# A change to a kernel

A Trainium2 kernel in raw Bass. Each change is traced through the code before it is run; then its result is given, and at the end why.

## The inputs

From the reference program:

~~~python
D_MODEL = 1024
BATCH = 1
SEQ = 512
DEPTH = 2
GRID_W = 64
CTX_LEN = 256
N_EVEN = (DEPTH + 1) // 2
N_ODD = DEPTH // 2
RNN_WIDTH = D_MODEL // 2
LRU_HEADS = 8
LRU_HEAD_DIM = RNN_WIDTH // LRU_HEADS
LRU_CONV = 4
LRU_C = 8.0
LRU_A_MIN = 0.9
LRU_A_MAX = 0.999
HYENA_WIDTH = D_MODEL // 2
HYENA_ORDER = 2
HYENA_SHORT_CONV = 3
FILTER_EMB = 33
FILTER_HIDDEN = 64
HYENA_DECAY_TARGET = 1e-2
HYENA_FAST_PCT = 0.3
HYENA_SLOW_PCT = 1.5
HYENA_SHIFT = 0.05
IN_WIDTH = 2 * RNN_WIDTH + (HYENA_ORDER + 1) * HYENA_WIDTH
CONF_KERNEL = 31
N_EXPERTS = 16
EC_CAPACITY = 2
EXPERT_FF = 1024
N_MOD = 6
EPS = 1e-6
DEPTH_2 = 1
N_MIXERS = 4
MIX_WIDTH = 256
HEAD_DIM = 64
N_HEADS = 4
NORM_EPS = 1e-6
NEG_INF = -1e30
GDN_CONV = 4
GDN_CHUNK = 64
SG_CHUNK = 128
SG_GROUPS = 4
SG_GROUP_DIM = MIX_WIDTH // SG_GROUPS
RWKV_DECAY_RANK = 64
RWKV_A_RANK = 64
RWKV_GN_EPS = 64e-5
RW_WIDTH = 3 * MIX_WIDTH + RWKV_DECAY_RANK + RWKV_A_RANK
NSA_KV_DIM = HEAD_DIM
NSA_CMP_LEN = 32
NSA_SEL_BLOCK = 64
def setup_inputs(seed=0):
    out = dict(first_inputs(seed))
    for name, value in second_inputs(seed + 1).items():
        if name != "x":
            out[name + "_2"] = value
    return out
def setup_inputs(seed=0):
    import zlib
    import numpy as np
    out = dict(_drawn_inputs(seed))
    spreads = {}
    factors = {'conv_a_b': 2.772,
     'lru_br': 51.932,
     'lru_bi': 27.395,
     'conv_b_b': 6.671,
     'filt_freq': 2.904,
     'cf_b1': 8.0,
     'cf_dw_b': 7.293,
     'cf_ln_b': 8.0,
     'cf_b2': 8.0,
     'sg_ln_gain_2': 4.685,
     'sg_ln_bias_2': 32.819,
     'sg_b_s_2': 3.004,
     'rw_w_up_2': 3.293,
     'rw_a0_2': 5.545,
     'rw_k_k_2': 136.26,
     'rw_k_a_2': 3.283,
     'rw_gn_bias_2': 8.0,
     'nsa_cmp_pos_2': 4.99,
     'gdn_norm_2': 2.736,
     'rw_gn_gain_2': 2.978}
    for name, (base, spread) in spreads.items():
        noise = np.random.default_rng([zlib.crc32(name.encode()), seed]).standard_normal(out[name].shape)
        drawn = base * np.exp(spread * noise) if base else spread * noise
        out[name] = jnp.asarray(drawn.astype(out[name].dtype))
    for name, factor in factors.items():
        out[name] = (out[name] * factor).astype(out[name].dtype)
    return out
~~~

## The kernel

This version passes the check below. Parts that the changes do not touch are left out, as marked.

~~~python
import math
import numpy as np
import concourse.bass as bass
from concourse import mybir
F32 = mybir.dt.float32
ALU = mybir.AluOpType
ACT = mybir.ActivationFunctionType
AXX = mybir.AxisListType.X
P = 128
T = 512
D = 1024
KD = D // P
NT = T // P
TC = 256
NE = 16
NPAIR = NE // 2
CAP = 2 * T // NE
FF = 1024
RW = 512
KR = RW // P
HD = 64
CH = 64
NCH = T // CH
LRU_C = 8.0
EPS = 1e-6
GRID_W = 64
CF_K = 31
NMOD = 6
FEMB, FHID = 33, 64
BIG = 1e30
NCMP = T // 16 - 1
SLOPES = [2.0 ** (-8.0 * (h + 1) / 4) for h in range(4)]
NRING = 12
LEVELS = 6
HALVES = [slice(0, 64), slice(64, 128)]
QKV, GZ, SU, SV, SZ, RK, RZ, NQ, NKV, NZ, NPROJ = 0, 6, 8, 10, 12, 14, 21, 23, 25, 28, 30
VEC = [("norm1_g", 16), ("norm2_g", 16), ("b_mod", 96), ("conv_a_w", 16), ("conv_a_b", 4),
       ("lru_br", 8), ("lru_bi", 8), ("lru_lam", 8), ("conv_b_w", 36), ("conv_b_b", 12),
       ("filt_bias", 8), ("cf_b1", 16), ("cf_dw_w", CF_K * 8), ("cf_dw_b", 8), ("cf_ln_g", 8),
       ("cf_ln_b", 8), ("cf_b2", 8), ("final_g", 8), ("norm_gain_2", 8), ("gdn_conv_2", 24),
       ("sg_ln_gain_2", 2), ("sg_ln_bias_2", 2), ("rw_mu_2", 7), ("rw_w0_2", 2), ("rw_a0_2", 2),
       ("rw_k_k_2", 2), ("rw_k_a_2", 2), ("rw_r_k_2", 2), ("rw_gn_gain_2", 2), ("rw_gn_bias_2", 2),
       ("final_gain_2", 8), ("c", 8), ("c_ctx", 8),
       ("gdn_norm_2", 1), ("filt_b1", 1), ("filt_b2", 1), ("filt_freq0", 1), ("filt_freq1", 1),
       ("gdn_a_log_2", 1), ("gdn_dt_bias_2", 1)]
VOFF, _n = {}, 0
for _name, _w in VEC:
    VOFF[_name] = _n
    _n += _w
NVEC = _n
CONST = [("ident", 128), ("ones", 128), ("blk1", 128), ("i64", 64), ("strict", 64), ("incl", 64),
         ("level", LEVELS * 64), ("reset", 512), ("sela", 256), ("selb", 256),
         ("iota", 128), ("dist", 512), ("distw", 384), ("cdist", 4 * 32), ("cmask", 4 * 32),
         ("tril", 128), ("pi", 1), ("sign", 128), ("signs", 1), ("strip", 4)]
COFF, _n = {}, 0
for _name, _w in CONST:
    COFF[_name] = _n
    _n += _w
NCONST = _n
def shape_constants():
    c = np.zeros((P, NCONST), np.float32)
    p = np.arange(P)[:, None]
    def put(name, a):
        c[:a.shape[0], COFF[name]:COFF[name] + a.shape[1]] = a
    t64 = np.arange(64)[None, :]
    put("ident", np.eye(P))
    put("ones", np.ones((P, P)))
    put("blk1", (p // 64 == np.arange(P)[None, :] // 64) * 1.0)
    put("i64", (p % 64 == t64) * 1.0)
    put("strict", (p % 64 < t64) * 1.0)
    put("incl", (p % 64 <= t64) * 1.0)
    put("level", np.concatenate([((t64 // b) % 2 == 1) * ((p % 64) // b == t64 // b - 1) * 1.0
                                 for b in (1 << i for i in range(LEVELS))], 1))
    put("reset", np.tile((np.arange(T) % CH != 0)[None, :] * 1.0, (P, 1)))
    sel = np.zeros((4, 2, P))
    for h in range(4):
# ... lines 77 to 83 stand in the diff
    m = np.arange(384)[None, :]
    d = p + 256 - m
    put("distw", np.where((d >= 0) & (d < 256), d, BIG))
    cd, cm = np.zeros((P, 4, 32)), np.zeros((P, 4, 32))
    for q in range(4):
        d = (128 * q + p) - (16 * np.arange(32)[None, :] + 31)
        cm[:, q] = (d >= 0) & (np.arange(32)[None, :] < NCMP)
        cd[:, q] = d * cm[:, q]
    put("cdist", cd.reshape(P, -1))
    put("cmask", cm.reshape(P, -1))
    put("tril", (p <= np.arange(P)[None, :]) * 1.0)
    put("pi", np.full((P, 1), math.pi))
    put("sign", (-1.0) ** np.arange(P)[None, :])
    put("signs", (-1.0) ** p)
    put("strip", (p == 32 * np.arange(4)[None, :]) * 1.0)
    return c
def dft_constants():
    half = T // 2
    bins = np.r_[0:T:2, 1:T:2]
    t = np.arange(half)
    ang = 2 * np.pi * np.outer(half - 0.5 - t, bins) / (2 * T)
    fwd = np.concatenate([np.cos(ang), np.sin(ang)], 1)
    fwd[:, T] = np.sin(np.pi * (half - 0.5 - t))
    inv = fwd.T / T
    inv[0] /= 2
    inv[T] /= 2
    fwd = fwd.reshape(2, P, 2 * T).transpose(1, 0, 2).reshape(P, -1)
    inv = inv.reshape(2 * NT, P, half).transpose(1, 0, 2).reshape(P, -1)
    ang = 2 * np.pi * np.outer(t, bins) / (2 * T)
    folded = np.concatenate([np.cos(ang), -np.sin(ang)], 1)
    folded[0, T + half:] = -np.sin(np.pi * bins[half:] / 2)
    folded = folded.reshape(2, P, 2 * T).transpose(1, 0, 2).reshape(P, -1)
    tt = np.linspace(0.0, 1.0, T)[:, None]
    bands = (FEMB - 1) // 2
    w = (2.0 * math.pi / T) * np.arange(T)[:, None]
    f = np.linspace(1e-4, bands - 1, bands)[None, :]
    z = np.concatenate([tt, np.cos(f * w), -np.sin(f * w)], -1)
    deltas = np.abs(np.linspace(math.log(1e-2) / 1.5, math.log(1e-2) / 0.3, RW))
    win = np.exp(-tt * deltas[None, :]) + 0.05
    win = np.concatenate([win[:half], win[half:half + 1], win[:half:-1]], 0)
    win = win.reshape(NT, P, RW).transpose(1, 0, 2).reshape(P, -1)
    return [np.ascontiguousarray(a.astype(np.float32)) for a in (fwd, inv, folded, z.T, win)]
class Kernel:
    def __init__(self, nc, a, known):
        self.nc, self.a, self.known, self.counted = nc, a, known, {}
        self.sems, self.count = {}, {}
        sb = lambda name, shape: nc.alloc_sbuf_tensor(name, shape, F32)
        self.V = sb("vecs", [P, NVEC])
        self.C = sb("consts", [P, NCONST])
        self.X = sb("residual", [P, KD, T])
        self.H = sb("normed", [P, KD, T])
        self.R = sb("rms", [P, T])
        self.SQ = sb("squares", [P, 2, T])
        self.W = sb("wring", [P, 2, KD, P])
        self.MOD = sb("mods", [P, 2, 48, 2])
        self.SM = sb("small", [P, 64])
        self.mrow = sb("mod_rows", [P, 512])
        self.RT = self.mrow[:, :].rearrange("p (i t) -> p i t", t=P)
        self.RS = [self.R, self.SQ[:, 0, :]]
        self.GA = sb("gains", [P, 5, 8])
        self.LW = sb("lru_state", [P, 2, 4])
        self.SPL = sb("lru_rate", [P, 3, 8])
        self.bank = [nc.alloc_psum_tensor(f"bank{i}", [P, 512], F32) for i in range(8)]
        self.base = -(-nc.sbuf_base // 32) * 32
    def sem(self, name):
        if name not in self.sems:
            self.sems[name] = self.nc.alloc_semaphore(name)
            self.count[name] = 0
        return self.sems[name]
    def up(self, sem, name=None, step=1):
        s = self.sem(sem)
        self.count[sem] += step
        if name is not None:
            assert name not in self.counted, name
            self.counted[name] = (sem, self.count[sem])
        return s, step
    def at(self, name):
        sem, value = self.known[name] if self.known else ("vector", 1)
        return self.sem(sem), value
    def vec(self, ins, name=None):
        ins.then_inc(*self.up("vector", name))
        self.nc.vector.wait_ge(self.sems["vector"], self.count["vector"])
    def act(self, ins, name=None):
        ins.then_inc(*self.up("scalar", name))
        self.nc.scalar.wait_ge(self.sems["scalar"], self.count["scalar"])
    def mm(self, out, lhsT, rhs, start=True, stop=True):
        return self.nc.tensor.matmul(out, lhsT, rhs, start=start, stop=stop, skip_group_check=True)
    def turn(self, out, in_, n=P):
        return self.nc.tensor.transpose(out, in_, self.con("ident", 0, n, 0, n))
# ... lines 173 to 215 left out
        ins = k.mm(k.bank[b][32 * g:32 * g + 32, 0:P], k.con("ones", 0, 32), src[:, g * P:(g + 1) * P], c == 0, c == kd - 1)
# ... lines 217 to 244 left out
        k.vec(v.scalar_tensor_tensor(out=dst(c), in0=src(c), scalar=k.GA[:, slot, c:c + 1], in1=k.bank[b][:, :],
                                     op0=ALU.mult, op1=ALU.mult), f"{name}.scaled{c}")
# ... lines 247 to 317 left out
def softplus_vector(k, name, x, tmp, tmp2, tmp3):
    v = k.nc.vector
    v.wait_ge(*k.at(f"{name}.exp"))
# ... lines 321 to 326 left out
        k.vec(v.scalar_tensor_tensor(out=tmp3, in0=tmp3, scalar=1.0 / d, in1=tmp2, op0=ALU.add, op1=ALU.mult))
    k.vec(v.scalar_tensor_tensor(out=tmp, in0=tmp3, scalar=1.0, in1=tmp, op0=ALU.add, op1=ALU.mult))
    k.vec(v.tensor_scalar(x, x, 0.0, None, ALU.max))
    k.vec(v.scalar_tensor_tensor(out=x, in0=tmp, scalar=2.0, in1=x, op0=ALU.mult, op1=ALU.add), f"{name}.softplus")
def softplus_scalar(k, name, x, tmp):
# ... lines 332 to 334 left out
    k.act(s.activation(tmp, tmp, ACT.Exp, scale=-1.0), f"{name}.exp")
# ... lines 336 to 344 left out
def adaln_tensor(k, wm, cs, layer):
    t, bank, slots = k.nc.tensor, k.bank, wm.shape[1]
    for n in range(24):
# ... lines 348 to 354 left out
        if c == KD - 1:
            t.wait_ge(*k.at("consts"))
            t.wait_ge(*k.at(f"ad{layer}.rows{i}"))
            for j in range(4):
                ins = k.turn(bank[5][:, j * P:(j + 1) * P], k.mrow[:, j * P:(j + 1) * P])
# ... lines 360 to 362 left out
    v, bank = k.nc.vector, k.bank
# ... lines 364 to 388 left out
        self.both = at.sb("filt_both", [FHID + 1, RW])
# ... lines 390 to 394 left out
        at = Place(k.nc, k.base)
# ... lines 396 to 430 left out
    t, bank = k.nc.tensor, k.bank
# ... lines 432 to 448 left out
def taps_tensor(k, f, o):
    t, bank = k.nc.tensor, k.bank
    for n in range(2):
# ... lines 452 to 459 left out
        for q, left in enumerate((f.hid[:, 1, cols], f.back[:, cols])):
            k.mm(bank[q][:, :], left, f.both[:, :])
            ins = k.mm(bank[2 + q][:, :], left, f.w3[:, 2 * o + 1, :])
# ... lines 463 to 465 left out
    t, bank = k.nc.tensor, k.bank
# ... lines 467 to 490 left out
    k.vec(v.scalar_tensor_tensor(out=dst, in0=q, scalar=-c1, in1=dst, op0=ALU.mult, op1=ALU.add))
    k.vec(v.scalar_tensor_tensor(out=dst, in0=q, scalar=-(2 * math.pi - c1), in1=dst, op0=ALU.mult, op1=ALU.add))
    k.vec(v.tensor_scalar(dst, dst, 3.1415925, -3.1415925, ALU.min, ALU.max), name)
def spectrum_vector(k, m, f):
    v, bank = k.nc.vector, k.bank
# ... lines 496 to 515 left out
    for c in range(KD):
        scaled_vector(k, "mc", c, m.xc[:, c, :], 1, m.rc[:, :], m.xc[:, c, :])
        scaled_vector(k, "mx", c, k.X[:, c, :], 0, k.R[:, :], k.H[:, c, :])
# ... lines 519 to 527 left out
    v, bank, q, parts = k.nc.vector, k.bank, f.q, f.parts
# ... lines 529 to 546 left out
    k.vec(k.nc.vector.scalar_tensor_tensor(out=dst, in0=src, scalar=k.GA[:, slot, c:c + 1], in1=r, op0=ALU.mult, op1=ALU.mult),
          f"{name}.scaled{c}")
def spectrum_scalar(k, m, f):
# ... lines 550 to 561 left out
    for j in range(9):
        kept_scalar(k, m, 0, j)
        if j < KD:
            s.wait_ge(*k.at(f"mc.scaled{j}"))
            k.act(s.activation(m.xc[:, j, :], m.xc[:, j, :], ACT.Identity, bias=k.MOD[:, 0, j, 1:2]), f"mc.shifted{j}")
            s.wait_ge(*k.at(f"mx.scaled{j}"))
            k.act(s.activation(k.H[:, j, :], k.H[:, j, :], ACT.Identity, bias=k.MOD[:, 0, j, 0:1]), f"mx.shifted{j}")
# ... lines 569 to 586 left out
def block_tensor(k, n, b, last=None):
# ... lines 588 to 591 left out
    for c in range(KD):
        ins = k.mm(k.bank[b][:, :], k.W[:, n % 2, c, :], k.H[:, c, :], c == 0, c == KD - 1)
# ... lines 594 to 600 left out
        ins = k.mm(k.bank[6][:, 0:TC], k.W[:, n % 2, c, :], m.xc[:, c, :], c == 0, c == KD - 1)
# ... lines 602 to 608 left out
    t, bank = k.nc.tensor, k.bank
# ... lines 610 to 616 left out
def unit_scalar(k, m, u):
    s, bank = k.nc.scalar, k.bank
# ... lines 619 to 626 left out
    for d in range(2):
        j = d * KR + c
        k.act(s.activation(q[:, d, 0, :], tmp[:, d, :], ACT.Tanh, scale=k.SPL[:, 1, j:j + 1]))
        k.act(s.activation(tmp[:, d, :], tmp[:, d, :], ACT.Exp, scale=k.SPL[:, 2, j:j + 1]))
# ... lines 631 to 637 left out
    k.vec(v.scalar_tensor_tensor(out=s, in0=a, scalar=1.0, in1=s, op0=ALU.add, op1=ALU.mult))
    k.vec(v.scalar_tensor_tensor(out=h, in0=a, scalar=1.0, in1=h, op0=ALU.add, op1=ALU.mult))
# ... lines 640 to 656 left out
def hyena_turn_tensor(k, m, o):
    t, bank = k.nc.tensor, k.bank
    for c in range(KR):
# ... lines 660 to 662 left out
        for q in range(2):
            for n in range(2):
                ins = k.turn(bank[2 * q + n][:, c * P:(c + 1) * P], m.xz[o][:, c, q, n * P:(n + 1) * P])
# ... lines 666 to 672 left out
    t, bank = k.nc.tensor, k.bank
# ... lines 674 to 684 left out
    v, bank, kf, sd = k.nc.vector, k.bank, m.kf, m.sd
# ... lines 686 to 698 left out
    t, bank = k.nc.tensor, k.bank
# ... lines 700 to 712 left out
    k.vec(v.scalar_tensor_tensor(out=front, in0=front, scalar=bias, in1=b[:, 0:TC], op0=ALU.mult, op1=ALU.add))
    k.vec(v.scalar_tensor_tensor(out=back, in0=back, scalar=bias, in1=b[:, 0:TC], op0=ALU.mult, op1=ALU.add))
# ... lines 715 to 726 left out
        ins = k.mm(k.bank[4 + i % 4][:, :], out_weights(k, m, i % 3)[:, c, :], m.pr[:, 4 + c, :], c == 0, c == KD - 1)
    return ins
def out_tensor(k, m):
# ... lines 730 to 735 left out
    for i in range(KD):
# ... lines 737 to 742 left out
        if i:
            strips_tensor(k, "e0.n", i - 1, KD, k.H[:, i - 1, :], 3)
    strips_tensor(k, "e0.n", KD - 1, KD, k.H[:, KD - 1, :], 3)
# ... lines 746 to 750 left out
        k.vec(v.scalar_tensor_tensor(out=k.X[:, i, :], in0=k.bank[4 + i % 4][:, :], scalar=k.MOD[:, 0, 16 + i, 0:1],
                                     in1=k.X[:, i, :], op0=ALU.mult, op1=ALU.add), f"wo.out{i}")
def mixer0_sync(k, m):
# ... lines 754 to 759 left out
    p.wait_ge(*k.at(f"mx.scaled{KD - 1}"))
# ... lines 761 to 771 left out
def mixer0_tensor(k, m):
# ... lines 773 to 775 left out
    t.wait_ge(*k.at(f"mx.shifted{KD - 1}"))
# ... lines 777 to 832 left out
    for c in range(KR):
        hyena_out_vector(k, m, 0, c)
        folded_vector(k, m, 1, c)
    all_steps(rows)
    hyena_products_vector(k, m, 1)
    for c in range(KR):
        gated_vector(k, m, c)
    for c in range(KR):
        hyena_out_vector(k, m, 1, c)
    out_vector(k, m)
    fence(k, "layer0", "vector")
def gated_vector(k, m, c):
    k.nc.vector.wait_ge(*k.at(f"in{16 + c}.out"))
    k.vec(k.nc.vector.tensor_tensor(m.pr[:, KR + c, :], m.pr[:, KR + c, :], m.pr[:, c, :], ALU.mult), f"ya{c}")
def mixer0_scalar(k, m):
    s = k.nc.scalar
    filter_loads(k, m)
    s.wait_ge(*k.at("vecs"))
    s.wait_ge(*k.at("cond.clear"))
    k.act(s.activation(m.cs[:, :, 0], k.vector_of("c", 0, 8), ACT.Silu))
    k.act(s.activation(m.cs[:, :, 1], k.vector_of("c_ctx", 0, 8), ACT.Silu), "cond")
    softplus_scalar(k, "rate", k.SPL[:, 0, :], k.SPL[:, 1, :])
    weave(None, steps_of(24), spectrum_scalar(k, m, m.filters))
    s.wait_ge(*k.at("rate"))
    for u in range(2 * KR):
        unit_scalar(k, m, u)
    for o in range(2):
        hyena_turn_scalar(k, m, o)
        for c in (2 * o, 2 * o + 1):
            s.wait_ge(*k.at(f"in{16 + c}.mm"))
            k.act(s.activation(m.pr[:, c, :], k.bank[6 + c % 2][:, :], ACT.Gelu_apprx_tanh), f"in{16 + c}.out")
    root_table_scalar(k)
    for c in range(KD):
        square_scalar(k, "e0.n", c, k.H[:, c, :], k.X[:, c, :], f"wo.out{c}")
    fence(k, "layer0", "scalar")
class Experts:
    def __init__(self, k, layer):
        L, at = f"_{layer}", Place(k.nc, k.base)
        self.layer, self.name = layer, f"e{layer}"
        self.ring = at.sb("experts" + L, [P, NRING, 2, FF])
        self.ht = at.sb("h_tm" + L, [P, NT, D])
        self.rt = at.sb("router" + L, [P, KD, NE])
        self.pb = at.sb("probs" + L, [P, NT, NE])
        self.sl = at.sb("slots" + L, [P, NT, NE])
        self.pet = at.sb("probs_e" + L, [NE, T])
        self.wk = at.sb("topk" + L, [NE, 2, T])
        self.mx = at.sb("max8" + L, [NE, 8])
        self.pm = at.sb("pick" + L, [P, NT, 2, CAP])
        self.pg = at.sb("give" + L, [P, NT, 2, CAP])
        self.pt = at.sb("give_t" + L, [P, T])
        self.hst = at.sb("hs_t" + L, [P, 2, 4, P])
        self.yy = at.sb("y" + L, [P, D])
        self.xr = k.W[:, 0, :, :].rearrange("p k c -> p (k c)")
        self.xs = k.W[:, 1, :, :]
        self.hs = k.SQ
        up = [(i, q, e, j) for i in range(NPAIR) for e in range(2) for j in range(4) for q in (1, 3)]
        down = [(i, 2, e, j) for i in range(NPAIR) for j in range(4) for e in range(2)]
        self.order = sorted(up + down, key=lambda x: x[0])
        self.unit = {x: n for n, x in enumerate(self.order)}
    def used(self, n):
        i, q, e, j = self.order[n]
        return f"{self.name}.down{i}.{j}" if q == 2 else f"{self.name}.up{i}.{e}.{j}.{q}"
def experts_sync(k, m):
    p, a = k.nc.sync, k.a
    p.dma_start(m.rt[:, :, :], a["router"][m.layer].rearrange("p (k e) -> p k e", k=KD)).then_inc(
        *k.up("router", f"{m.name}.router", 16))
    w = {q: a[f"exp_w{q}"][m.layer].rearrange("e (j k p) f -> e j p k f", j=4, p=P) for q in (1, 3, 2)}
    for n, (i, q, e, j) in enumerate(m.order):
        if n >= NRING:
            p.wait_ge(*k.at(m.used(n - NRING)))
        p.dma_start(m.ring[:, n % NRING, :, :], w[q][2 * i + e, j]).then_inc(*k.up(f"ring{n % NRING}", f"{m.name}.w{n}", 16))
def route_tensor(k, m):
    t, bank, name = k.nc.tensor, k.bank, m.name
    spread_tensor(k, f"{name}.n", 2)
    t.wait_ge(*k.at(f"{name}.router"))
    for c in range(KD):
        t.wait_ge(*k.at(f"{name}.h.shifted{c}"))
        ins = k.mm(bank[0][0:NE, :], m.rt[:, c, :], k.H[:, c, :], c == 0, c == KD - 1)
    ins.then_inc(*k.up("tensor", f"{name}.logits"))
    t.wait_ge(*k.at(f"{name}.rows"))
# ... lines 913 to 943 stand in the diff
    strips_vector(k, f"{name}.n", KD, 3)
    modulated_vector(k, f"{name}.h", f"{name}.n", 2, lambda c: k.X[:, c, :], 2, lambda c: k.H[:, c, :])
    v.wait_ge(*k.at(f"{name}.logits"))
    k.vec(v.tensor_copy(m.pet[:, :], bank[0][0:NE, :]), f"{name}.rows")
    v.wait_ge(*k.at(f"{name}.columns"))
    lg = bank[1][:, 0:NT * NE].rearrange("p (n e) -> p n e", n=NT)
# ... lines 950 to 970 stand in the diff
    iota = k.con("iota", 0, CAP).unsqueeze(1).unsqueeze(1).broadcast_to([P, NT, 2, CAP])
    so = m.sl[:, :, 2 * i:2 * i + 2].unsqueeze(3).broadcast_to([P, NT, 2, CAP])
    k.vec(k.nc.vector.tensor_tensor(m.pm[:, :, :, :], iota, so, ALU.is_equal), f"{m.name}.pick{i}")
def give_vector(k, m, i):
    po = m.pb[:, :, 2 * i:2 * i + 2].unsqueeze(3).broadcast_to([P, NT, 2, CAP])
    k.vec(k.nc.vector.tensor_tensor(m.pg[:, :, :, :], m.pm[:, :, :, :], po, ALU.mult), f"{m.name}.give{i}")
def gather_tensor(k, m, i):
    t, bank = k.nc.tensor, k.bank
    t.wait_ge(*k.at(f"{m.name}.pick{i}"))
    for h in range(2):
        for n in range(NT):
            ins = k.mm(bank[6 + h][:, :], m.pm[:, n, :, :], m.ht[:, n, 512 * h:512 * h + 512], n == 0, n == NT - 1)
        ins.then_inc(*k.up("tensor", f"{m.name}.gather{i}.{h}"))
def gather_scalar(k, m, i):
    for h in range(2):
        k.nc.scalar.wait_ge(*k.at(f"{m.name}.gather{i}.{h}"))
        k.act(k.nc.scalar.copy(m.xr[:, 512 * h:512 * h + 512], k.bank[6 + h][:, :]), f"{m.name}.xr{i}.{h}")
def turn_tensor(k, m, i):
    k.nc.tensor.wait_ge(*k.at(f"{m.name}.xr{i}.1"))
    for h in range(2):
        for c in range(4):
            ins = k.turn(k.bank[6 + h][:, c * P:(c + 1) * P], m.xr[:, (4 * h + c) * P:(4 * h + c + 1) * P])
        ins.then_inc(*k.up("tensor", f"{m.name}.turn{i}.{h}"))
def turn_scalar(k, m, i):
    for h in range(2):
        k.nc.scalar.wait_ge(*k.at(f"{m.name}.turn{i}.{h}"))
        k.act(k.nc.scalar.copy(m.xs[:, 4 * h:4 * h + 4, :], fm3(k.bank[6 + h][:, :], 4)), f"{m.name}.xs{i}.{h}")
def up_tensor(k, m, i, e):
    t = k.nc.tensor
    for j in range(4):
        for q, w in ((0, 1), (1, 3)):
            n = m.unit[i, w, e, j]
            t.wait_ge(*k.at(f"{m.name}.w{n}"))
            for c in range(2):
                for f in range(2):
                    ins = k.mm(k.bank[2 - 2 * e + q][HALVES[f], :], m.xs[:, 2 * j + c, 64 * e:64 * e + 64],
                               m.ring[:, n % NRING, c, 512 * f:512 * f + 512], j + c == 0, j == 3 and c == 1)
            ins.then_inc(*k.up("tensor", m.used(n)))
def up_scalar(k, m, i, e):
    k.nc.scalar.wait_ge(*k.at(m.used(m.unit[i, 3, e, 3])))
    k.act(k.nc.scalar.activation(m.hs[:, e, :], k.bank[2 - 2 * e][:, :], ACT.Silu), f"{m.name}.silu{i}.{e}")
def up_vector(k, m, i, e):
    v = k.nc.vector
    v.wait_ge(*k.at(f"{m.name}.silu{i}.{e}"))
    k.vec(v.tensor_tensor(m.hs[:, e, :], m.hs[:, e, :], k.bank[3 - 2 * e][:, :], ALU.mult), f"{m.name}.hs{i}.{e}")
def hidden_tensor(k, m, i, e):
    t, bank = k.nc.tensor, k.bank
    if i:
        t.wait_ge(*k.at(f"{m.name}.add{i - 1}.{6 + e}"))
    t.wait_ge(*k.at(f"{m.name}.hs{i}.{e}"))
    for c in range(4):
        ins = k.turn(bank[4 + e][:, c * P:(c + 1) * P], m.hs[:, e, c * P:(c + 1) * P])
    ins.then_inc(*k.up("tensor", f"{m.name}.hidden{i}.{e}"))
def hidden_scalar(k, m, i, e):
    k.nc.scalar.wait_ge(*k.at(f"{m.name}.hidden{i}.{e}"))
    k.act(k.nc.scalar.copy(m.hst[:, e, :, :], fm3(k.bank[4 + e][:, :], 4)), f"{m.name}.hst{i}.{e}")
def scatter_tensor(k, m, i, behind=None):
    t = k.nc.tensor
    t.wait_ge(*k.at(f"{m.name}.yy{i}.1"))
    t.wait_ge(*k.at(f"{m.name}.pt{i}"))
    for c in range(KD):
        if c >= 2:
            t.wait_ge(*k.at(f"{m.name}.add{i}.{c - 2}"))
        k.mm(k.bank[4 + c % 2][:, :], m.yy[:, c * P:(c + 1) * P], m.pt[:, :]).then_inc(*k.up("tensor", f"{m.name}.scatter{i}.{c}"))
        if behind:
            behind(c)
def scatter_vector(k, m, i):
    v = k.nc.vector
    for c in range(KD):
        v.wait_ge(*k.at(f"{m.name}.scatter{i}.{c}"))
        k.vec(v.scalar_tensor_tensor(out=k.X[:, c, :], in0=k.bank[4 + c % 2][:, :], scalar=k.MOD[:, m.layer, 40 + c, 0:1],
                                     in1=k.X[:, c, :], op0=ALU.mult, op1=ALU.add), f"{m.name}.add{i}.{c}")
def down_tensor(k, m, i):
    t = k.nc.tensor
    t.wait_ge(*k.at(f"{m.name}.hst{i}.1"))
    for j in range(4):
        slot = [m.unit[i, 2, e, j] for e in range(2)]
        for e in range(2):
            t.wait_ge(*k.at(f"{m.name}.w{slot[e]}"))
        for c in range(2):
# ... lines 1051 to 1056 left out
def experts_tensor(k, m, behind):
    t, bank = k.nc.tensor, k.bank
# ... lines 1059 to 1061 left out
    for i in range(NPAIR):
# ... lines 1063 to 1067 left out
        for n in range(NT):
            ins = k.turn(bank[7][:, n * P:(n + 1) * P], m.pg[:, n, :, :].rearrange("p e c -> p (e c)"))
# ... lines 1070 to 1124 left out
        at = Place(k.nc, k.base)
# ... lines 1126 to 1131 left out
def mixer1_tensor(k, m):
    t, bank = k.nc.tensor, k.bank
# ... lines 1134 to 1138 left out
    project_tensor(k, "c1", 2 * KD, lambda c: k.H[:, c, :], T, means)
    strips_tensor(k, "cm", KD - 1, KD, m.y[:, KD - 1, :], 3)
    spread_tensor(k, "cm", 2)
    for c in range(KD):
        strips_tensor(k, "cn", c, KD, k.H[:, c, :], 4)
# ... lines 1144 to 1148 left out
    project_tensor(k, "c2", KD, lambda c: k.H[:, c, :], T, squares)
    strips_tensor(k, "e1.n", KD - 1, KD, m.y[:, KD - 1, :], 3)
    fence(k, "layer1", "tensor")
def mixer1_scalar(k, m):
    s = k.nc.scalar
    strips_scalar(k, "c0")
    modulate_scalar(k, "c0", lambda c: k.MOD[:, 1, c, 0:1], lambda c: k.H[:, c, :])
# ... lines 1156 to 1159 left out
    for c in range(KD):
        square_scalar(k, "cn", c, k.H[:, c, :], m.y[:, c, :], f"cf.centred{c}")
    strips_scalar(k, "cn")
    for c in range(KD):
        s.wait_ge(*k.at(f"cf.normed{c}"))
        k.act(s.activation(k.H[:, c, :], m.y[:, c, :], ACT.Silu, bias=k.vector_of("cf_ln_b", c), scale=k.vector_of("cf_ln_g", c)))
# ... lines 1166 to 1170 left out
def mixer1_vector(k, m):
    v, bank, u, gs = k.nc.vector, k.bank, m.u, m.gs
    gain_vector(k, 0, "norm1_g", 8, 1, 8)
    strips_vector(k, "c0", KD, 3)
    modulated_vector(k, "c0", "c0", 2, lambda c: k.X[:, c, :], 0, lambda c: k.H[:, c, :])
# ... lines 1176 to 1195 left out
    for c in range(KD):
        k.vec(v.tensor_tensor(m.y[:, c, :], m.y[:, c, :], bank[2][:, :], ALU.add), f"cf.centred{c}")
# ... lines 1198 to 1210 left out
        at = Place(k.nc, k.base)
# ... lines 1212 to 1220 left out
        self.at, self.til, self.qt, self.aq, self.kh = (d.sb("delta_" + n, [P, 4, T]) for n in ("at", "til", "qt", "aq", "kh"))
        self.bv, self.aak, self.ark, self.vv, self.kv = (d.sb("delta_" + n, [P, 2, T]) for n in ("bv", "aak", "ark", "v", "kv"))
        self.lam = d.sb("delta_lam", [P, 4, NCH])
        self.up = d.sb("rw_up", [P, 256])
# ... lines 1225 to 1245 left out
class Gates:
    ORDER = [NPROJ + 8 * q + m for m in range(KD) for q in range(4)]
    def __init__(self, k, engine):
        self.k, self.engine, self.n, self.full = k, engine, 0, None
    def __next__(self):
# ... lines 1251 to 1256 left out
        if self.engine == "tensor":
# ... lines 1258 to 1262 left out
            for c in (2 * q, 2 * q + 1):
                ins = k.mm(k.bank[(3, 7)[u]][:, :], k.W[:, u, c, :], k.H[:, c, :], c == 0, c == KD - 1)
# ... lines 1265 to 1319 left out
    k.vec(v.scalar_tensor_tensor(out=x, in0=k.bank[b][:, :], scalar=-1.0 / HD, in1=x, op0=ALU.mult, op1=ALU.add))
# ... lines 1321 to 1329 left out
def tile_products_tensor(k, name, b, left, right):
    for n in range(NCH):
        for r in HALVES:
            ins = k.mm(k.bank[b][r, n * CH:(n + 1) * CH], left[r, n * CH:(n + 1) * CH], right[r, n * CH:(n + 1) * CH])
# ... lines 1334 to 1346 left out
    t, bank, PJ, SL = k.nc.tensor, k.bank, m.pj, m.sl
# ... lines 1348 to 1371 left out
def gdn_prepare_scalar(k, m):
# ... lines 1373 to 1382 left out
    k.act(s.activation(SM[0:4, 0:1], k.vector_of("gdn_a_log_2", parts=4), ACT.Exp))
    k.act(s.activation(SL[32:36, :], SL[32:36, :], ACT.Sigmoid), "gp.beta")
    yield
    for p in range(2):
        yield
        s.wait_ge(*k.at(f"gp{p}.args"))
        k.act(s.activation(DD, DD, ACT.Exp))
        k.act(s.activation(E, E, ACT.Exp))
        k.act(s.activation(B, B, ACT.Exp), f"gp{p}.exp")
# ... lines 1392 to 1396 left out
def gdn_prepare_vector(k, m):
    v, bank, PJ, SL, SM = k.nc.vector, k.bank, m.pj, m.sl, k.SM
# ... lines 1399 to 1423 left out
    for p in range(2):
# ... lines 1425 to 1435 left out
        v.wait_ge(*k.at(f"gp{p}.exp"))
        k.vec(v.tensor_copy(m.lam[:, p, :], fm3(B, NCH)[:, :, CH - 1]))
        k.vec(v.tensor_tensor(m.qt[:, p, :], q, B, ALU.mult))
        k.vec(v.scalar_tensor_tensor(out=m.til[:, p, :], in0=key, scalar=-1.0, in1=B, op0=ALU.mult, op1=ALU.mult))
# ... lines 1440 to 1447 left out
        k.vec(v.scalar_tensor_tensor(out=E, in0=E, scalar=-1.0, in1=BB, op0=ALU.mult, op1=ALU.mult))
# ... lines 1449 to 1469 left out
        k.vec(v.scalar_tensor_tensor(out=y, in0=y, scalar=k.vector_of("gdn_norm_2"), in1=E, op0=ALU.mult, op1=ALU.mult))
        k.vec(v.tensor_tensor(y, y, m.pj[:, GZ + p, :], ALU.mult))
def rwkv_prepare_tensor(k, m):
    t, bank, PJ = k.nc.tensor, k.bank, m.pj
# ... lines 1474 to 1506 left out
def rwkv_prepare_scalar(k, m):
    s, bank, PJ = k.nc.scalar, k.bank, m.pj
# ... lines 1509 to 1513 left out
    for p in range(2):
# ... lines 1515 to 1523 left out
        k.act(s.activation(lw, lw, ACT.Exp))
        k.act(s.activation(e, L, ACT.Exp), f"rp{p}.exp")
        yield
        s.wait_ge(*k.at(f"rp{p}.rest"))
        k.act(s.activation(lw, lw, ACT.Exp))
        k.act(s.activation(L, L, ACT.Exp, scale=-1.0), f"rp{p}.exp2")
# ... lines 1530 to 1534 left out
def rwkv_prepare_vector(k, m):
    v, bank, PJ = k.nc.vector, k.bank, m.pj
# ... lines 1537 to 1541 left out
        k.vec(v.scalar_tensor_tensor(out=x, in0=lw, scalar=k.vector_of("rw_mu_2", c), in1=x, op0=ALU.mult, op1=ALU.add),
              "rw.mixed" if c == 6 else None)
        yield
    for p in range(2):
# ... lines 1546 to 1550 left out
        k.vec(v.tensor_scalar(lw, lw, -math.exp(-0.5), None, ALU.mult))
# ... lines 1552 to 1559 left out
        k.vec(v.scalar_tensor_tensor(out=key, in0=e, scalar=1.0, in1=key, op0=ALU.add, op1=ALU.mult))
        k.vec(v.tensor_tensor(aa, aa, kk, ALU.mult))
        k.vec(v.scalar_tensor_tensor(out=e, in0=r, scalar=k.vector_of("rw_r_k_2", p), in1=key, op0=ALU.mult, op1=ALU.mult),
              f"rp{p}.rk")
# ... lines 1564 to 1568 left out
        v.wait_ge(*k.at(f"rp{p}.exp"))
        k.vec(v.scalar_tensor_tensor(out=til, in0=kk, scalar=-1.0, in1=lw, op0=ALU.mult, op1=ALU.mult))
# ... lines 1571 to 1616 left out
def products_tensor(k, name, b, left, right):
    for n in range(NCH):
        c = slice(n * CH, (n + 1) * CH)
        for r in HALVES:
            ins = k.mm(k.bank[b][r, c], left[r, c], right(r, c))
# ... lines 1622 to 1678 left out
    t, bank = k.nc.tensor, k.bank
# ... lines 1680 to 1730 left out
    v, bank = k.nc.vector, k.bank
# ... lines 1732 to 1747 left out
def spatial_tensor(k, m, filler):
    t, bank, PJ = k.nc.tensor, k.bank, m.pj
# ... lines 1750 to 1752 left out
    for n in range(NT):
        if n >= 2:
            t.wait_ge(*k.at(f"sp.v{n - 2}"))
        for c in range(2):
            ins = k.turn(bank[1 + n % 2][:, c * P:(c + 1) * P], PJ[:, SV + c, n * P:(n + 1) * P])
# ... lines 1758 to 1786 left out
    v, bank, PJ = k.nc.vector, k.bank, m.pj
# ... lines 1788 to 1805 left out
def keys_tensor(k, m):
    t, bank, PJ = k.nc.tensor, k.bank, m.pj
    yield
    t.wait_ge(*k.at("ky.sigmoid"))
    for n in range(NT):
        b = bank[NBANKS[n]]
        for q in range(2):
            k.turn(b[:, q * P:(q + 1) * P], PJ[:, NKV + 1 + q, n * P:(n + 1) * P])
        ins = k.turn(b[:, 256:352], m.sl[:, n * P:(n + 1) * P], 96)
# ... lines 1815 to 1845 left out
    v, bank, PJ = k.nc.vector, k.bank, m.pj
# ... lines 1847 to 1881 left out
def head_tensor(k, m, u, c, h):
# ... lines 1883 to 1895 left out
    for j, (o, w, _) in enumerate(blocks):
        ins = k.turn(bb[j // 4][0:w, (j % 4) * P:(j % 4 + 1) * P], m.sc[:, u, o:o + w])
# ... lines 1898 to 1902 left out
        ins = k.mm(bb[0][r, 0:P], val, m.pt[0:w, u, j * P:(j + 1) * P], j == 0, j == len(blocks) - 1)
    ins.then_inc(*k.up("tensor", f"{name}.mixed"))
    yield
def head_scalar(k, m, u, c, h):
# ... lines 1907 to 1911 left out
    for b, (lo, hi) in enumerate(((0, n1 * P), (512, 512 + n2 * P), (896, 896 + NCMP))):
        k.act(s.activation(sc[:, lo:hi], sc[:, lo:hi], ACT.Exp, bias=m.ms[:, u, b:b + 1], accum_out=m.ms[:, u, 3 + b:4 + b]),
              f"{name}.exp" if b == 2 else None)
# ... lines 1915 to 1925 left out
def head_vector(k, m, u, c, h):
# ... lines 1927 to 1935 left out
    k.vec(v.scalar_tensor_tensor(out=sc[:, 0:n1 * P], in0=k.con("dist", 384 - P * c), scalar=-SLOPES[h],
                                 in1=b0[:, 0:n1 * P], op0=ALU.mult, op1=ALU.add))
    k.vec(v.scalar_tensor_tensor(out=sc[:, 512:512 + n2 * P], in0=k.con("distw", 384 - P * n2), scalar=-SLOPES[h],
                                 in1=b1[:, 0:n2 * P], op0=ALU.mult, op1=ALU.add))
    x = sc[:, 896:896 + NCMP]
    k.vec(v.scalar_tensor_tensor(out=x, in0=cd[:, c, 0:NCMP], scalar=-SLOPES[h], in1=b1[:, 384:384 + NCMP],
                                 op0=ALU.mult, op1=ALU.add))
# ... lines 1943 to 1947 left out
    v.wait_ge(*k.at(f"{name}.exp"))
# ... lines 1949 to 2005 left out
def second_tensor(k, m):
    t, bank = k.nc.tensor, k.bank
# ... lines 2008 to 2010 left out
    for c in range(KD):
        t.wait_ge(*k.at(f"n2.out{c}"))
        ins = k.mm(bank[0][0:96, :], k.W[:, 0, c, 0:96], k.H[:, c, :], c == 0, c == KD - 1)
    ins.then_inc(*k.up("tensor", "small.mm"))
    fence(k, "small", "tensor")
    project_tensor(k, "w2", NPROJ, lambda c: k.H[:, c, :], T)
# ... lines 2017 to 2033 left out
    def squares(i):
        if i:
            strips_tensor(k, "n3", i - 1, KD, k.H[:, i - 1, :], 3)
    project_tensor(k, "w3", KD, lambda c: m.mix[:, c, :], T, squares)
    strips_tensor(k, "n3", KD - 1, KD, k.H[:, KD - 1, :], 3)
    spread_tensor(k, "n3", 2)
def second_scalar(k, m):
# ... lines 2041 to 2065 left out
    for c in range(KD):
        square_scalar(k, "n3", c, k.H[:, c, :], k.X[:, c, :], f"w3.out{c}")
    strips_scalar(k, "n3")
def two_norms_vector(k):
    v, bank, r1, r2 = k.nc.vector, k.bank, k.RT[:, 0, :], k.RT[:, 1, :]
# ... lines 2071 to 2073 left out
    k.vec(v.scalar_tensor_tensor(out=r2, in0=bank[2][:, 0:P], scalar=1.0 / D, in1=r1, op0=ALU.mult, op1=ALU.mult))
# ... lines 2075 to 2081 left out
    for c in range(KD):
        k.vec(v.scalar_tensor_tensor(out=k.H[:, c, :], in0=k.X[:, c, :], scalar=k.GA[:, 3, c:c + 1], in1=bank[5][:, :],
# ... lines 2084 to 2116 left out
def build(nc, a, known):
# ... lines 2118 to 2126 left out
    experts_scalar(k, experts0, lambda c, ready: square_scalar(k, "c0", c, k.H[:, c, :], k.X[:, c, :], ready))
    mixer1_scalar(k, mixer1)
    def both_squares(c, ready):
        square_scalar(k, "n1", c, k.H[:, c, :], k.X[:, c, :], ready)
# ... lines 2131 to 2134 left out
    def first_sums(c):
        for i in (c - 2,) if 2 <= c < KD - 1 else (KD - 3, KD - 2, KD - 1) if c == KD - 1 else ():
            strips_tensor(k, "c0", i, KD, k.H[:, i, :], 3)
    experts_tensor(k, experts0, first_sums)
    mixer1_tensor(k, mixer1)
    def both_sums(c):
        for i in (c - 2,) if 2 <= c < KD - 1 else (KD - 3, KD - 2, KD - 1) if c == KD - 1 else ():
            strips_tensor(k, "n1", i, KD, k.H[:, i, :], 3)
# ... lines 2143 to 2168 left out
def arrange(inp):
# ... lines 2170 to 2196 left out
    f["router"] = np.ascontiguousarray(A["router"].reshape(2, KD, P, NE).transpose(0, 2, 1, 3).reshape(2, P, -1))
# ... lines 2198 to 2232 left out
~~~

## The check

Each version is built for the chip and then run in the instruction-level simulator with its race detector on. The run must end, and the outputs must be finite and agree with the reference within bounds. A version can fail by a data race, a semaphore race, a deadlock, NaN or inf, wrong values, a read of memory that it has not written, or a refusal by the build. The simulator fills memory that was never written with NaN and refuses most reads of bytes that still belong to an earlier tile.

## Change 1, to the kernel above

~~~diff
--- before.py
+++ after.py
@@ -77,7 +77,7 @@
         sel[h, h // 2, 64 * (h % 2):64 * (h % 2) + 64] = 1.0
     put("sela", sel.reshape(4, 256))
     c[32:36, COFF["selb"]:COFF["selb"] + 256] = sel.reshape(4, 256)
-    put("iota", np.tile(np.arange(P)[None, :] % 64, (P, 1)))
+    put("iota", np.tile(np.arange(P)[None, :] % 64 + 1, (P, 1)))
     m = np.arange(512)[None, :]
     d = p + 384 - m
     put("dist", np.where(d >= 0, d, BIG))
@@ -913,31 +913,36 @@
     for n in range(NT):
         ins = k.turn(bank[1][:, n * NE:(n + 1) * NE], m.pet[:, n * P:(n + 1) * P], NE)
     ins.then_inc(*k.up("tensor", f"{name}.columns"))
-    for n in range(NT):
-        for h in range(2):
-            if n >= 2:
-                t.wait_ge(*k.at(f"{name}.ht{n - 2}.{h}"))
-            for c in range(4):
-                ins = k.turn(bank[4 + (2 * n + h) % 4][:, c * P:(c + 1) * P], k.H[:, 4 * h + c, n * P:(n + 1) * P])
-            ins.then_inc(*k.up("tensor", f"{name}.h_tm{n}.{h}"))
+    tokens_tensor(k, m, 0)
     t.wait_ge(*k.at(f"{name}.softmax"))
     for n in range(NT):
         ins = k.turn(bank[2][0:NE, n * P:(n + 1) * P], m.pb[:, n, :])
     ins.then_inc(*k.up("tensor", f"{name}.probs"))
+    for n in range(1, NT):
+        tokens_tensor(k, m, n)
     t.wait_ge(*k.at(f"{name}.ranks"))
     for n in range(NT):
         ins = k.turn(bank[3][:, n * NE:(n + 1) * NE], m.wk[:, 0, n * P:(n + 1) * P], NE)
     ins.then_inc(*k.up("tensor", f"{name}.slots"))
+    t.wait_ge(*k.at(f"{name}.ht{NT - 1}.1"))
+def tokens_tensor(k, m, n):
+    t = k.nc.tensor
+    for h in range(2):
+        if n >= 2:
+            t.wait_ge(*k.at(f"{m.name}.ht{n - 2}.{h}"))
+        for c in range(4):
+            ins = k.turn(k.bank[4 + (2 * n + h) % 4][:, c * P:(c + 1) * P], k.H[:, 4 * h + c, n * P:(n + 1) * P])
+        ins.then_inc(*k.up("tensor", f"{m.name}.h_tm{n}.{h}"))
 def route_scalar(k, m):
     s, bank, name = k.nc.scalar, k.bank, m.name
     strips_scalar(k, f"{name}.n")
     modulate_scalar(k, f"{name}.h", lambda c: k.MOD[:, m.layer, 24 + c, 0:1], lambda c: k.H[:, c, :])
+    s.wait_ge(*k.at(f"{name}.centred"))
+    k.act(s.activation(m.pb[:, :, :], m.pb[:, :, :], ACT.Exp), f"{name}.exp")
     for n in range(NT):
         for h in range(2):
             s.wait_ge(*k.at(f"{name}.h_tm{n}.{h}"))
             k.act(s.copy(m.ht[:, n, 512 * h:512 * h + 512], bank[4 + (2 * n + h) % 4][:, :]), f"{name}.ht{n}.{h}")
-    s.wait_ge(*k.at(f"{name}.centred"))
-    k.act(s.activation(m.pb[:, :, :], m.pb[:, :, :], ACT.Exp), f"{name}.exp")
 def route_vector(k, m):
     v, bank, name, SM = k.nc.vector, k.bank, m.name, k.SM
     gain_vector(k, 2, "norm2_g", 8 * m.layer, m.layer, 32)
@@ -950,21 +955,20 @@
     pr = m.pb[:, :, :]
     k.vec(v.tensor_reduce(SM[:, 0:NT], lg, AXX, ALU.max))
     k.vec(v.tensor_tensor(pr, lg, SM[:, 0:NT].unsqueeze(2).broadcast_to([P, NT, NE]), ALU.subtract), f"{name}.centred")
+    k.vec(v.memset(m.pet[:, :], 1.0))
     v.wait_ge(*k.at(f"{name}.exp"))
     k.vec(v.tensor_reduce(SM[:, 8:8 + NT], pr, AXX, ALU.add))
     k.vec(v.reciprocal(SM[:, 8:8 + NT], SM[:, 8:8 + NT]))
     k.vec(v.tensor_tensor(pr, pr, SM[:, 8:8 + NT].unsqueeze(2).broadcast_to([P, NT, NE]), ALU.mult), f"{name}.softmax")
     v.wait_ge(*k.at(f"{name}.probs"))
     wk = m.wk
-    k.vec(v.tensor_copy(wk[:, 0, :], bank[2][0:NE, :]))
     for r in range(CAP // 8):
-        k.vec(v.max(m.mx[:, :], wk[:, r % 2, :]))
-        k.vec(v.match_replace(wk[:, (r + 1) % 2, :], m.mx[:, :], wk[:, r % 2, :], -1.0))
+        left = wk[:, r % 2, :] if r else bank[2][0:NE, :]
+        k.vec(v.max(m.mx[:, :], left))
+        k.vec(v.match_replace(wk[:, (r + 1) % 2, :], m.mx[:, :], left, -1.0))
     k.vec(v.tensor_scalar(wk[:, 1, :], wk[:, 0, :], -1.0, None, ALU.is_equal))
-    k.vec(v.memset(m.pet[:, :], 1.0))
     k.vec(v.tensor_tensor_scan(wk[:, 0, :], m.pet[:, :], wk[:, 1, :], 0.0, ALU.mult, ALU.add))
-    k.vec(v.tensor_tensor(wk[:, 0, :], wk[:, 0, :], wk[:, 1, :], ALU.mult))
-    k.vec(v.tensor_scalar(wk[:, 0, :], wk[:, 0, :], -1.0, None, ALU.add), f"{name}.ranks")
+    k.vec(v.tensor_tensor(wk[:, 0, :], wk[:, 0, :], wk[:, 1, :], ALU.mult), f"{name}.ranks")
     v.wait_ge(*k.at(f"{name}.slots"))
     k.vec(v.tensor_copy(m.sl[:, :, :], bank[3][:, 0:NT * NE].rearrange("p (n e) -> p n e", n=NT)))
 def pick_vector(k, m, i):
~~~

### Trace

1. Hunks in order.
 - Constant `iota`: values change from 0..63 to 1..64, tiled twice over 128 columns.
 - `route_tensor`: the `h_tm` transposes (banks 4 to 7, from `k.H`) become `tokens_tensor`. Token 0 goes before the `softmax` wait, tokens 1 to 3 between `probs` and the `ranks` wait. A wait on `ht3.1` is added at the end.
 - `route_scalar`: the `centred` wait and the Exp on `m.pb` move ahead of the eight `ht` copies.
 - `route_vector`: the memset of `m.pet` moves up behind `centred`. The copy of bank 2 into `wk[:, 0, :]` goes, and round 0 of the top-k reads bank 2 directly. The subtraction of 1 goes, and `ranks` moves to the product.

2. Do the numbering changes agree? After the scan, `wk[:, 0, :]` holds a running count of picked tokens. The multiply by the mask in `wk[:, 1, :]` leaves 1..64 for picked tokens and 0 for the rest. CAP = 2 * 512 / 16 = 64. `pick_vector` takes `k.con("iota", 0, CAP)`, columns 0 to 63, now 1..64, and compares with `is_equal`. Slot s (0-based) is hit by count s + 1, formerly count - 1 = s. Unpicked tokens carried -1 and now carry 0, and neither value occurs in its iota row. The integers up to 64 pass exactly through fp32 and the identity transpose. The printed code has one reader of `iota` and one of `m.sl`; readers in omitted lines cannot be judged.

3. Top-k rounds: CAP // 8 = 8.
 - r = 0: `left` is `bank[2][0:NE, :]`, and `match_replace` writes `wk[:, 1, :]`.
 - r = 1: reads `wk[:, 1, :]`, writes `wk[:, 0, :]`.
 - r = 4: reads `wk[:, 0, :]`, written by r = 3, and writes `wk[:, 1, :]`.
 - r = 7: reads half 1, writes half 0.
 The mask then reads half 0 and writes half 1. Is `wk[:, 0, :]` read before anything writes it, now that the copy is gone? The conditional `if r else bank[2][0:NE, :]` avoids that; its first read is at r = 2, after r = 1 wrote it. Values are probabilities, so -1.0 still marks picked entries only, and 8 * 8 = 64 are marked.

4. Is a PSUM operand legal for `max` and `match_replace`? The Trainium skill (PSUM) lets VectorE read PSUM in any dtype at aligned addresses and forbids two tensor inputs from PSUM, with the match-load and replace pair not counted among those. Here only `left` is in PSUM; `m.mx` is SBUF, and outputs are SBUF. The operand is 16 partitions by 512 fp32, exactly one bank, starting at partition 0. No dual-PSUM read arises.

5. Bank 2 is now read for longer, through round 0. The vector queue waits on `{name}.probs`, attached to the last of four transposes into bank 2, so all 512 columns are there: n = 0 writes 0:128, n = 3 writes 384:512. Who writes bank 2 afterwards? TensorE next runs tokens 1 to 3 in banks 4 to 7, then waits on `ranks`, which the vector queue raises after all rounds. The later `up_tensor` uses bank 2 for e = 0, behind that wait. No collision in bank 2.

6. `m.pet` memset, moved. Its readers before the scan are the `columns` transposes, `k.turn(bank[1]..., m.pet[:, n * P:...], NE)`. The vector queue executes `v.wait_ge(*k.at(f"{name}.columns"))` before computing `centred`, and the memset comes after `centred`. The semaphore is on the last transpose, and matmuls complete in program order. So the reads are over. Between the memset and the scan, does anything write `m.pet`? The lines printed write only SM, `pr`, `wk` and `m.mx`. `k.vec` waits for its own completion after each instruction, so the scan sees the ones.

7. Scalar order and deadlock. Scalar now waits on `centred` before copying any tokens. `centred` needs `logits`, `rows` and `columns`; TensorE issues the `columns` transposes before token 0, without needing an `ht` copy. Token 0 has n = 0, so `if n >= 2` skips the waits. TensorE then waits on `softmax`, which needs Exp, which needs `centred`. None needs `ht`. After Exp, Scalar waits on `h_tm0.0`, already issued ahead of the softmax wait, and copies. `h_tm1.0` comes after `probs`, which needs only `softmax`. Then n = 2 waits on `ht0.0` and `ht0.1`, n = 3 on `ht1.0` and `ht1.1`; Scalar reaches each after already issued transposes. `ranks` waits on vector work behind `probs`. No cycle.

8. Banks of the token transposes: n = 0 uses 4, 5; n = 1 uses 6, 7; n = 2 uses 4, 5; n = 3 uses 6, 7. Bank 4 for n = 2, h = 0 is written after `ht0.0`, the copy that reads it. Bank 7 for n = 3, h = 1 follows `ht1.1`. Meanwhile vector reads bank 1 (for `centred`) and bank 2 (for round 0), neither in 4 to 7. The ready condition of `k.H` is unchanged: the logits loop waited for each `h.shifted{c}`, c = 0..7, on the same queue.

9. What did the old order guarantee that the new one loses? Formerly Exp stood after all eight copies, so the `softmax` wait on TensorE also covered `ht`. `gather_tensor` reads `m.ht[:, n, ...]` and overwrites banks 6 and 7, waiting only on `pick{i}`. In the new order neither `softmax` nor `ranks` nor `pick0` implies `ht3.1`. Is the gather then racing? The closing line is the added `t.wait_ge(*k.at(f"{name}.ht{NT - 1}.1"))`. `k.act` makes Scalar wait on its own semaphore after each copy, so that count implies all eight copies. Both the read of `ht` and the reuse of banks 6 and 7 are covered, and banks 4, 5 too for `hidden_tensor`.

10. Did the vector engine rely on the same implication? Through `exp` it used to know the copies were done. Its later printed writes are `m.pm`, `m.pg`, `m.sl`, `m.hs`, `k.X`; none is `m.ht` or `k.H`, and it does not write banks 4 to 7. Its `scatter` reads follow TensorE, which has passed the `ht3.1` wait. Scalar's later write of `k.H` in `square_scalar` follows its own waits on every `h_tm`, so the transposes' reads of `k.H` are done.

11. `m.pb`: Exp reads after `centred`, vector divides after `exp`, TensorE transposes after `softmax`. Scalar touches `m.pb` no more. `wk[:, 0, :]` is read by the slot transposes after `ranks`, now on the product, the last writer. The `slots` wait then guards bank 3 and `m.sl`.

12. Semaphores and names. `tokens_tensor` forms `{m.name}.h_tm{n}.{h}` with four n and two h, each once per layer, so the assert in `up` holds. Counts on "tensor", "scalar" and "vector" are recorded in issue order by `up`, with one engine incrementing each of them in the printed code. The new wait names a recorded value.

13. Weighing. The riskiest access is the gather's read of `m.ht` and overwrite of banks 6 and 7 once Exp leads the copies; `t.wait_ge(*k.at(f"{name}.ht{NT - 1}.1"))` closes it. The shift by one is matched by `iota`, and round 0 from PSUM is legal and guarded by `ranks`. The remaining doubt is an omitted reader of `iota`. The forecast is that the version passes.

Verdict before the run: it passes the check (chance of passing: 93 in 100).

### Result

The version passed the check.

## Why change 1 passed

A near version failed with a data race:

~~~text
PsumBankConflict: PSUM bank conflict (core 0): PE WRITE(bank6) and the earlier Activation READ(bank6) both use PSUM bank 6, partitions 0-31, and nothing orders them: the earlier instruction is Activation instruction #188 and engine PE is only synchronized with Activation instructions through #185.
Prior Instruction I-4479 : ACT TensorCopy wait:S[tensor]>=171 out=[dt.float32@h_tm_0_77_set+3072:[[4096, 128], [1, 512]]] in=[dt.float32@bank6_set:[[512, 128], [1, 512]]]  update:S[scalar]++1
[cut]
~~~

From that version to this one:

~~~diff
--- before.py
+++ after.py
@@ -925,4 +925,5 @@
         ins = k.turn(bank[3][:, n * NE:(n + 1) * NE], m.wk[:, 0, n * P:(n + 1) * P], NE)
     ins.then_inc(*k.up("tensor", f"{name}.slots"))
+    t.wait_ge(*k.at(f"{name}.ht{NT - 1}.1"))
 def tokens_tensor(k, m, n):
     t = k.nc.tensor
~~~

The change moves Exp on Scalar ahead of the eight `ht` copies. Before it, TensorE's wait on `softmax` also covered those copies, because Exp followed them in Scalar's order. Now `softmax` and `ranks` say nothing of them, and `gather_tensor`, which waits in its own body only on `pick{i}`, overwrites banks 6 and 7 and reads all of `m.ht`. The line `t.wait_ge(*k.at(f"{name}.ht{NT - 1}.1"))` restores the order.

The near version lacks only that line. Its message names an ACT read of bank 6 into `h_tm_0_77_set+3072`: 3072 = 3 * 1024 + 0 * 512, which is copy `ht3.0`, and bank 4 + 6 % 4 = 6. It is Activation #188. PE was synchronized through #185, three copies earlier, which is `ht1.1`, the last wait in `tokens_tensor` at n = 3, h = 1. The PE write is not identified beyond bank 6, partitions 0-31; it is likely the first gather, h = 0.

The rule comes from the message, and the Trainium skill (PSUM) agrees: two engines may not use one bank and quadrant unordered, and the chip raises a collision error rather than stalling. Neither version was run on a chip. The renumbering holds by the code: ranks 1 to 64 meet `iota` 1 to 64.

The trace in hindsight. The forecast was right. Step 9 decided it: it saw that Exp used to stand after the copies, that banks 6 and 7 and `m.ht` were left uncovered, and that the added wait covers them. The near version's message confirms this for bank 6.

Step 10 is false in one list: "Its later printed writes are `m.pm`, `m.pg`, `m.sl`, `m.hs`, `k.X`". After `exp` the vector queue also writes `SM`, `m.pb`, `m.mx` and `m.wk`. None of these four is `m.ht`, `k.H` or banks 4 to 7. Later in the kernel the queue's printed writes include `m.y` in `mixer1_vector` and `k.H` in `two_norms_vector`, so the step's "none is `m.ht` or `k.H`" holds only for the expert code of this layer.

The pass settles, for the simulator, the doubt in steps 2 and 13 about an omitted reader of `iota`, and the PSUM operand of step 4. Steps 2 and 10 kept to printed lines where others are left out.

To carry over. When an instruction moves ahead of others on its engine, list what waits on its semaphore used to imply about those others, and check that each later reuse of their banks and buffers is still ordered behind them.
